# A change to a kernel

A Trainium2 kernel in Tile for eight cores. Each change is traced through the code before it is run; then its result is given, and at the end why.

## The inputs

From the reference program:

~~~python
D_MODEL = 1024
BATCH = 1
SEQ = 256
DEPTH = 2
GRID_W = 64
NA_HEADS = 8
NA_HEAD_DIM = 64
NA_WIDTH = NA_HEADS * NA_HEAD_DIM
NA_KH_MAX = 8
NA_KW = 16
FN_GROUPS = 8
FN_GROUP_DIM = 64
FN_WIDTH = FN_GROUPS * FN_GROUP_DIM
LRU_BLOCKS = 8
LRU_BLOCK_DIM = 64
LRU_WIDTH = LRU_BLOCKS * LRU_BLOCK_DIM
LRU_C = 8.0
CONV_W = 4
CONV_PAD_LEFT = 2
N_BRANCH = 3
BRANCH_WIDTH = 512
SPLITS = [NA_WIDTH, 2 * NA_WIDTH, 3 * NA_WIDTH, 3 * NA_WIDTH + FN_WIDTH,
          3 * NA_WIDTH + FN_WIDTH + LRU_WIDTH, 3 * NA_WIDTH + FN_WIDTH + 2 * LRU_WIDTH]
IN_COLS = 3 * NA_WIDTH + FN_WIDTH + 2 * LRU_WIDTH + N_BRANCH * D_MODEL
D_FF = 3 * D_MODEL
N_EXPERTS = 8
TOP_K = 2
D_FF_EXPERT = D_FF // TOP_K
N_DENSE = (DEPTH + 1) // 2
N_MOE = DEPTH // 2
RMS_EPS = 1e-6
kernel_name = 'hybrid_na_fnet_rglru_moe_encoder'
_drawn_inputs = setup_float32
def setup_float32(seed: int = 0) -> dict:
    key = jax.random.key(0)
    ks = jax.random.split(key, 24)
    f32 = jnp.float32
    def nrm(kk, shape, scale):
        return jax.random.normal(kk, shape, f32) * scale
    a_c = jax.random.uniform(ks[11], (DEPTH, 2, LRU_WIDTH), f32, 0.9, 0.999)
    a_base = a_c ** (1.0 / LRU_C)
    lru_lambda = jnp.log(a_base) - jnp.log1p(-a_base)
    return {
        'x': nrm(ks[0], (BATCH, SEQ, D_MODEL), 1.0),
        'norm_mix_g': 1.0 + nrm(ks[1], (DEPTH, D_MODEL), 0.02),
        'w_in': nrm(ks[2], (DEPTH, D_MODEL, IN_COLS), D_MODEL ** -0.5),
        'b_in': nrm(ks[3], (DEPTH, IN_COLS), 0.02),
        'na_rpb': nrm(ks[4], (DEPTH, NA_HEADS, 2 * NA_KH_MAX - 1, 2 * NA_KW - 1), 0.02),
        'conv_w': nrm(ks[5], (DEPTH, CONV_W, LRU_WIDTH), CONV_W ** -0.5),
        'conv_b': nrm(ks[6], (DEPTH, LRU_WIDTH), 0.02),
        'lru_wa': nrm(ks[7], (DEPTH, 2, LRU_BLOCKS, LRU_BLOCK_DIM, LRU_BLOCK_DIM), LRU_BLOCK_DIM ** -0.5),
        'lru_ba': nrm(ks[8], (DEPTH, 2, LRU_WIDTH), 0.02),
        'lru_wx': nrm(ks[9], (DEPTH, 2, LRU_BLOCKS, LRU_BLOCK_DIM, LRU_BLOCK_DIM), LRU_BLOCK_DIM ** -0.5),
        'lru_bx': nrm(ks[10], (DEPTH, 2, LRU_WIDTH), 0.02),
        'lru_lambda': lru_lambda,
        'w_branch': nrm(ks[12], (DEPTH, N_BRANCH, BRANCH_WIDTH, D_MODEL), BRANCH_WIDTH ** -0.5),
        'w_out': nrm(ks[13], (DEPTH, D_MODEL, D_MODEL), D_MODEL ** -0.5),
        'norm_ffn_g': 1.0 + nrm(ks[14], (DEPTH, D_MODEL), 0.02),
        'ffn_w_gu': nrm(ks[15], (N_DENSE, D_MODEL, 2 * D_FF), D_MODEL ** -0.5),
        'ffn_w_down': nrm(ks[16], (N_DENSE, D_FF, D_MODEL), D_FF ** -0.5),
        'router_w': nrm(ks[17], (N_MOE, D_MODEL, N_EXPERTS), D_MODEL ** -0.5),
        'moe_w_gu': nrm(ks[18], (N_MOE, N_EXPERTS, D_MODEL, 2 * D_FF_EXPERT), D_MODEL ** -0.5),
        'moe_w_down': nrm(ks[19], (N_MOE, N_EXPERTS, D_FF_EXPERT, D_MODEL), D_FF_EXPERT ** -0.5),
        'final_g': 1.0 + nrm(ks[20], (D_MODEL,), 0.02),
    }
def setup_float32(seed=0):
    import zlib
    import numpy as np
    out = dict(_drawn_inputs(seed))
    spreads = {}
    factors = {'na_rpb': 14.599, 'lru_ba': 26.001, 'lru_bx': 7.631, 'final_g': 8.692}
    for name, (base, spread) in spreads.items():
        noise = np.random.default_rng([zlib.crc32(name.encode()), seed]).standard_normal(out[name].shape)
        drawn = base * np.exp(spread * noise) if base else spread * noise
        out[name] = __import__('jax').numpy.asarray(drawn.astype(out[name].dtype))
    for name, factor in factors.items():
        out[name] = (out[name] * factor).astype(out[name].dtype)
    return out
def setup_inputs():
    return {k: jnp.asarray(v).astype(jnp.bfloat16) for k, v in setup_float32(0).items()}
~~~

## The kernel

This version passes the check below. Parts that the changes do not touch are left out, as marked.

~~~python
import contextlib
import numpy as np
import concourse.bass as bass
from concourse import mybir
BF = mybir.dt.bfloat16
F16 = mybir.dt.float16
F32 = mybir.dt.float32
ALU = mybir.AluOpType
AF = mybir.ActivationFunctionType
RG = [list(range(8))]
ALL = ("core_a", "core_b", "hbm")
CAP = 96
def input_shard_spec():
    return {
        "na_rpb": (None, ALL, None, None),
        "conv_w": (None, None, ALL),
        "conv_b": (None, ALL),
        "lru_wa": (None, None, ALL, None, None),
        "lru_wx": (None, None, ALL, None, None),
        "lru_ba": (None, None, ALL),
        "lru_bx": (None, None, ALL),
        "lru_lambda": (None, None, ALL),
# ... lines 23 to 45 left out
def kernel(tc, ins, outs):
    nc = tc.nc
    out = outs[0]
    T = _tables()
    dr = {k: nc.inline_tensor(v, name="tbl_" + k) for k, v in T.items()}
    pid = nc.partition_id()
    with contextlib.ExitStack() as es:
# ... lines 53 to 57 left out
        def W(shape, dt, name, tag=None):
            return wp.tile(shape, dt, name=name, tag=tag or name)
        def S(shape, dt, name, bufs=1, tag=None):
            return ap.tile(shape, dt, name=name, tag=tag or name, bufs=bufs)
        def PS(shape=(128, 512), dt=F32):
            return pp.tile(list(shape), dt, name="bank", tag="bank")
        es.enter_context(tc.manual_schedule(engines={mybir.EngineType.PE, mybir.EngineType.Pool}))
        sy, sc, ve, po, pe = nc.sync, nc.scalar, nc.vector, nc.gpsimd, nc.tensor
        def after(dma, inst):
            tc.add_manual_dep(dma.ins, inst.ins.name,
                              mybir.DependencyInfo(mybir.DependencyClass.Sync, mybir.DependencyReason.DATA))
        one16 = W([128, 128], F16, "one16")
        po.memset(one16[:], 1.0)
        identb = W([128, 128], BF, "identb")
        ident = W([128, 128], F16, "ident")
        def where(out_, in_, pattern, base, mult, op, fill=0.0):
            po.affine_select(out=out_, in_=in_, pattern=pattern, compare_op=op, fill=fill, base=base, channel_multiplier=mult)
        where(identb[:], one16[:], [[-1, 128]], 0, 1, ALU.is_equal)
        where(ident[:], one16[:], [[-1, 128]], 0, 1, ALU.is_equal)
        xt = S([128, 2, 1024], BF, "xt", tag="rcv")
        for h in range(2):
            sy.dma_start(out=xt[:, h], in_=ins["x"][0, h * 128:h * 128 + 128, :])
        gn = W([128, 2, 8], BF, "gn")
        sc.dma_start(out=gn[:], in_=ins["norm_mix_g"].rearrange("l (p s) -> p l s", s=8))
        wa = [W([128, 8, 7, 64], BF, f"wa{l}") for l in range(2)]
        wg = [W([128, 8, 3, 128], BF, f"wg{l}") for l in range(2)]
        wb, wo = {}, {}
        SEG = {"q": 0, "k": 1, "v": 2, "uf": 3, "ux": 4, "ug": 5}
        PLACE = [("ux", 0), ("q", 2), ("uf", 3), ("k", 4), ("ug", 5), ("v", 6)]
        win = [ins["w_in"][l].rearrange("(p s) c -> p s c", s=8) for l in range(2)]
        def load_wa(l, nm):
            pl = dict(PLACE)[nm]
            return sy.dma_start(out=wa[l][:, :, pl, :], in_=win[l][:, :, bass.ds(pid * 64 + SEG[nm] * 512, 64)])
        def load_wg(l, k):
            return sy.dma_start(out=wg[l][:, :, k, :], in_=win[l][:, :, bass.ds(pid * 128 + 3072 + k * 1024, 128)])
        def load_wb(l):
            wb[l] = W([128, 3, 4, 128], BF, f"wb{l}", tag="wb")
            return sy.dma_start(out=wb[l][:], in_=ins["w_branch"][l].rearrange("k (p s) c -> p k s c", s=4))
        def load_wo(l):
            wo[l] = W([128, 8, 128], BF, f"wo{l}", tag="wo")
            return sy.dma_start(out=wo[l][:], in_=ins["w_out"][l].rearrange("(p s) c -> p s c", s=8))
# ... lines 99 to 101 left out
        def load_lrp(j, nm):
            po.dma_start(out=lrp[:, j, :], in_=ins[nm].rearrange("l a d -> (a d) l"))
        load_lrp(0, "lru_lambda")
        for h in range(2):
            po.dma_start(out=cw[h * 64:h * 64 + 64], in_=ins["conv_w"].rearrange("l t d -> d l t"))
        braw = W([128, 2, 2, 64], BF, "braw")
        for j, nm in enumerate(("lru_wa", "lru_wx")):
            po.dma_start(out=braw[:, j], in_=ins[nm].rearrange("l a o c d -> (a o c) l d"))
        for j, nm in ((1, "lru_ba"), (2, "lru_bx")):
            load_lrp(j, nm)
# ... lines 112 to 120 left out
        def load_rb(l):
            return sy.dma_start(out=rb[:, l], in_=bass.AP(rpt, l * 465 + 4 * 31 - 48, [[1, 64], [31, 7], [1, 64]]))
# ... lines 123 to 158 left out
        def mgu_load(m, q, b):
            o = b * 1536 + m * 256
            return lambda: sy.dma_start(out=mgu[:, q * 4:q * 4 + 4, o:o + 256], in_=mgv[:, q * 4:q * 4 + 4, o:o + 256])
# ... lines 162 to 171 left out
        def mdn_load(e, i, n):
            def go():
                if e + i == 0:
                    t = [W([128, 6, 1024], BF, "mdna", tag="fgu"), W([128, 3, 1024], BF, "mdnb", tag="fdn"), W([128, 3, 1024], BF, "mdnc", tag="wg0")]
                    mdn.extend([(t[0], i) for i in range(6)] + [(t[1], i) for i in range(3)] + [(t[2], i) for i in range(3)])
                t, j = mdn[i]
                return sy.dma_start(out=t[:, j:j + n, e * 512:e * 512 + 512], in_=mdv[:, i:i + n, e * 512:e * 512 + 512])
            return go
        late += [mdn_load(e, i, n) for e in range(2) for i, n in ((0, 3), (3, 3), (6, 3), (9, 2), (11, 1))]
        late += [lambda: sy.dma_start(out=fg[:], in_=ins["final_g"][bass.ds(pid * 128, 128)].rearrange("(o c) -> o c", o=1).to_broadcast([128, 128]))]
        def release(n, inst):
            for _ in range(n):
                if late:
                    after(late.pop(0)(), inst)
# ... lines 186 to 197 left out
        def behind(second, first):
            tc.add_manual_dep(second.ins, first.ins.name,
                              mybir.DependencyInfo(mybir.DependencyClass.NoSync, mybir.DependencyReason.DATA))
        turn = [0]
        st = {}
        def entry(*dsts):
            turn[0] += 1
            cm = tc.collective(replica_groups=RG, shared_outs=list(dsts), sems=len(dsts), stream=("even", "odd")[turn[0] % 2])
            return cm, cm.__enter__()
        def bcast(*jobs, entered=None):
            cm, cc = entered or entry(*[j[0] for j in jobs])
            incs = []
            for i, (dst, src, pattern, sizes, form) in enumerate(jobs):
                incs.append(cc.remote_dma_broadcast_einops(dst, src, remote_sem=cc.sems[i], sizes=sizes, **{form: pattern}))
            for i, j in enumerate(jobs):
                cc.wait_inc(cc.sems[i], incs[i], acquire=[j[0]])
            cm.__exit__(None, None, None)
        def r_pow(ms, ims):
            rc = S([128, 2], F32, "rc")
            po.tensor_tensor(rc[:], ms[:], half[:], ALU.pow)
            return ms, rc, ims
        def r_diag(ms, rc, want_rms):
            dr_ = S([128, 2, 128], F16, "dr")
            for h in range(2):
                st["dr"] = ve.tensor_scalar(dr_[:, h, :], ident[:], rc[:, h:h + 1], None, ALU.mult)
            if not want_rms:
                return dr_, None
            rm_ = S([128, 2], F32, "rmsc")
            ve.tensor_tensor(rm_[:], ms[:], rc[:], ALU.mult)
            dm = S([128, 2, 128], F16, "dm")
            for h in range(2):
                st["dm"] = ve.tensor_scalar(dm[:, h, :], ident[:], rm_[:, h:h + 1], None, ALU.mult)
            return dr_, dm
        def r_spread(dr_):
            pr = PS()
            pe.matmul(pr[:, 0:256], one16[:], dr_[:].rearrange("p a b -> p (a b)"), start=True, stop=True)
            r = S([128, 256], F32, "r")
            sc.activation(r[:], pr[:, 0:256], AF.Copy)
            return pr, r
        def scaled(hown, gcol):
            hg = S([128, 256], F32, "hg")
            po.tensor_scalar(hg[:], hown[:], gcol[0], None, ALU.mult)
            return hg
        def residual(pds, hown, hg, gcol, n, mm, busy, meanwhile=None):
            hn = S([128, 256], F32, "hown", bufs=2)
            sso = S([128, 2], F32, "sso")
            xg = S([128, 2, 8, 128], F16, "xg", bufs=2)
            pss = PS()
            jobs = []
            sqs = []
            for t in range(2):
                mm(t)
                tok = slice(t * 128, t * 128 + 128)
                x16 = S([128, 128], F16, f"x16{t}", bufs=2)
                ix = ve.scalar_tensor_tensor(x16[:], pds[t][:, 0:128], gcol[1], hg[:, tok], ALU.mult, ALU.add)
                behind(ve.scalar_tensor_tensor(hn[:, tok], pds[t][:, 0:128], 0.5, hown[:, tok], ALU.mult, ALU.add), ix)
                sq = S([128, 128], BF, f"sqo{t}")
                sc.activation(sq[:], hn[:, tok], AF.Square)
                sqs.append(sq)
                jobs.append((xg[:, t], x16[:], "R (d s) f -> S (R d) s f", {"s": 8}, "repeat"))
            fill(busy, 4)
            fill(x16[:], 2, 128)
            for t in range(2):
                pe.matmul(pss[:, t:t + 1], sqs[t][:], ones[:, 0:1], start=True, stop=True)
            release(n, ve.tensor_scalar(sso[:], pss[:, 0:2], 1.0 / 1024, 1e-6 / 8, ALU.mult, ALU.add))
            ssa = S([128, 8, 2], F32, "ssa")
            jobs.append((ssa[:], sso[:], "R p f -> S p R f", None, "repeat"))
            bcast(*jobs)
            if meanwhile is not None:
                meanwhile()
                fill(x16[:], 2, 128)
            else:
                fill(x16[:], 12, 128)
            ms = S([128, 2], F32, "ms")
            ims = ve.tensor_reduce(ms[:], ssa[:].rearrange("p r h -> p h r"), axis=mybir.AxisListType.X, op=ALU.add)
            return xg, r_pow(ms, ims), hn
        scrap = pw.tile([128, 512], F32, name="scrap")
        def fill(src, n, w=256):
            for _ in range(n):
                pe.matmul(scrap[:, 0:w], ident[0:src.shape[0], :], src, start=True, stop=True)
        def mixer(l, xg, rcs, st, gcol, n0, n1, n2, n3, hook):
            w = wa[l]
            ms, rc, _ = rcs
            def half(ps, c0, t):
                for s in range(8):
                    lh = w[:, s, c0:c0 + 2, :].rearrange("p a b -> p (a b)")
                    i_ = pe.matmul(ps[:, t * 128:t * 128 + 128], lh, xg[:, t, s, :], start=(t == 0 and s == 0), stop=False)
                return i_
            def whole(ps, c0):
                for s in range(8):
                    lh = w[:, s, c0:c0 + 2, :].rearrange("p a b -> p (a b)")
                    i_ = pe.matmul(ps[:, 0:256], lh, xg[:, :, s, :], start=(s == 0), stop=False)
                return i_
            def close(ps, c0):
                lh = brep[:, l, c0:c0 + 2, :].rearrange("p a b -> p (a b)")
                for h in range(2):
                    pe.matmul(ps[:, h * 128:h * 128 + 128], lh, dm[:, h, :], start=False, stop=(h == 1))
            def value(h):
                for s in range(8):
                    pe.matmul(pv[:, h, 0:64], xg[:, h, s, :], w[:, s, 6, :], start=(h == 0 and s == 0), stop=False)
            def close_value():
                for h in range(2):
                    pe.matmul(pv[:, h, 0:64], dm[:, h, :], brep[:, l, 6, :], start=False, stop=(h == 1))
            def conv():
                pc = PS()
                for h, sl, fl in ((0, slice(2, 258), slice(0, 64)), (1, slice(256, 0, -1), slice(64, 128))):
                    ve.tensor_tensor(uxp[fl, sl], p3[fl, 0:256], r[fl], ALU.mult)
                for t in range(4):
                    pe.matmul(pc[:, 0:256], dg[:, l, t, :], uxp[:, t:t + 256], start=(t == 0), stop=(t == 3))
                return pc
            p3 = PS()
            p1 = PS()
            p2 = PS()
            pv = PS((128, 2, 256))
            if l == 0:
                drd, dm = rr0
                prep_bias(0)
                spin(6)
                release(n0, whole(p3, 0))
                pr, r = r_spread(drd)
                spin(3)
                close(p3, 0)
                whole(p1, 2)
                close(p1, 2)
                hook(0)
                pc = conv()
                hook(1)
            else:
                release(n0, half(p3, 0, 0))
                half(p1, 2, 0)
                half(p3, 0, 1)
                half(p1, 2, 1)
                drd, dm = r_diag(ms, rc, True)
                pr, r = r_spread(drd)
                close(p3, 0)
                close(p1, 2)
                whole(p2, 4)
                close(p2, 4)
                pc = conv()
            c = S([128, 256], F16, "c")
            qf = S([128, 256], F16, "qf")
            kg = S([128, 256], F16, "kg")
            prr = PS((128, 2, 256))
            pS = PS((128, 2, 256))
            def gates_in():
                for j in range(2):
                    pe.matmul(prr[:, j, :], bd[:, j, l, :], c[:], start=True, stop=True)
            def scores():
                for qt in range(2):
                    pe.matmul(pS[:, qt, :], qf[0:64, qt * 128:qt * 128 + 128], kg[0:64, :], start=True, stop=True)
            if l == 0:
                ic_ = ve.tensor_scalar(c[:], pc[:, 0:256], cbf[:, l:l + 1], None, ALU.add)
                gates_in()
                whole(p2, 4)
                close(p2, 4)
                behind(ve.tensor_tensor(qf[:], p1[:, 0:256], r[:], ALU.mult), ic_)
                ve.tensor_tensor(kg[:], p2[:, 0:256], r[:], ALU.mult)
                scores()
            else:
                ve.tensor_tensor(qf[:], p1[:, 0:256], r[:], ALU.mult)
                ve.tensor_tensor(kg[:], p2[:, 0:256], r[:], ALU.mult)
                ic_ = ve.tensor_scalar(c[:], pc[:, 0:256], cbf[:, l:l + 1], None, ALU.add)
                scores()
                gates_in()
            value(0)
            value(1)
            close_value()
            yAB = S([128, 4, 2, 256], F16, "yAB")
            yC = S([128, 4, 256], F16, "yC")
            ent = entry(yAB[:], yC[:])
            u = kg[64:128, :]
            u2 = S([128, 256], F32, "u2")
            sc.activation(u2[64:128], u, AF.Square, scale=0.044715 ** 0.5)
            tr = S([128, 256], F32, "tr")
            sc.activation(tr[:], prr[:, 0, :], AF.Tanh, scale=0.5, bias=lbh[:, 1, l:l + 1])
            a = S([128, 256], F32, "a")
            a2 = S([128, 256], F32, "a2")
            def decay():
                ia = sc.activation(a[:], tr[:], AF.Exp, scale=nsp4[:, l:l + 1], bias=nsp4[:, l:l + 1])
                po.tensor_tensor(a2[:], a[:], a[:], ALU.mult)
                return ia
            if l == 0:
                decay()
            vt = S([128, 2, 64], F16, "vt")
            sm = S([128, 2, 256], F32, "sm")
            mx = S([128, 2], F32, "mx")
            nm = S([128, 2], F32, "nm")
            pr_ = S([128, 2, 256], F16, "pr_")
            sums = S([128, 2], F32, "sums")
            for qt in range(2):
                j = 2 - 2 * qt
                ism = ve.tensor_tensor_reduce(sm[:, qt, :], pS[:, qt, :], bias8[:, l, j:j + 4, :].rearrange("p a b -> p (a b)"), 1.0, -3e38, ALU.add, ALU.max, mx[:, qt:qt + 1])
                if qt:
                    behind(ism, inm)
                inm = ve.tensor_scalar(nm[:, qt:qt + 1], mx[:, qt:qt + 1], -0.125, None, ALU.mult)
                iex = sc.activation(pr_[:, qt, :], sm[:, qt, :], AF.Exp, scale=0.125, bias=nm[:, qt:qt + 1], accum_out=sums[:, qt:qt + 1])
            behind(ve.scalar_tensor_tensor(u2[64:128], u2[64:128], 1.0, u, ALU.add, ALU.mult), inm)
            th = S([128, 256], F32, "th")
            if l:
                ia = decay()
                behind(ia, iex)
                iex = ia
            ith = sc.activation(th[:], tr[:], AF.Tanh, scale=sp4[:, l:l + 1], bias=sp4[:, l:l + 1])
            behind(ith, iex)
            tg = S([128, 256], F32, "tg")
            itg = sc.activation(tg[64:128], u2[64:128], AF.Tanh, scale=0.7978845608028654)
            behind(itg, ith)
            ti = S([128, 256], F32, "ti")
            behind(sc.activation(ti[:], prr[:, 1, :], AF.Tanh, scale=0.5, bias=lbh[:, 2, l:l + 1]), itg)
            pA = PS((128, 2, 256))
            for j, tail in enumerate((cds, ncds)):
                pe.matmul(pA[:, j, 0:128], qf[64:128, 0:128], cds[64:128, :], start=True, stop=False)
                pe.matmul(pA[:, j, 0:128], qf[64:128, 128:256], tail[64:128, :], start=False, stop=True)
            behind(ve.tensor_copy(vt[:], pv[:, :, 0:64]), inm)
            fa = S([128, 2, 128], F16, "fa")
            behind(ve.tensor_copy(fa[:], pA[:, :, 0:128]), inm)
            yab = S([64, 2, 256], F16, "yab")
            gs = S([128, 3, 256], F32, "gs")
            def gate(k, pg=None, span=range(8)):
                pg = pg or PS()
                for s in span:
                    pe.matmul(pg[:, 0:256], wg[l][:, s, k, :], xg[:, :, s, :], start=(s == 0), stop=(s == 7))
                return pg, lambda: ve.tensor_tensor(gs[:, k, :], pg[:, 0:256], r[:], ALU.mult)
            _, gate0 = gate(0)
            p16 = S([128, 2, 256], F16, "p16")
            for qt in range(2):
                ve.reciprocal(sums[:, qt:qt + 1], sums[:, qt:qt + 1])
                ip = ve.tensor_scalar(p16[:, qt, :], pr_[:, qt, :], sums[:, qt:qt + 1], None, ALU.mult)
            pB = PS()
            for o in range(2):
                for j in range(2):
                    pe.matmul(pB[0:64, o:256:2], fa[:, o, j * 64:j * 64 + 64], seq[:, j, o, :], start=(j == 0), stop=(j == 1))
            iy1 = ve.tensor_copy(yab[:, 1, :], pB[0:64, 0:256])
            behind(iy1, ip)
            pT = PS((128, 2, 256), F16)
            for qt in range(2):
                for kt in range(2):
                    pe.transpose(pT[:, kt, qt * 128:qt * 128 + 128], p16[:, qt, kt * 128:kt * 128 + 128], ident[:])
            pg1, _ = gate(1, span=range(6))
            pTs = S([128, 2, 256], F16, "pTs")
            for kt in range(2):
                ip = ve.tensor_scalar(pTs[:, kt, :], pT[:, kt, :], rc[:, kt:kt + 1], None, ALU.mult)
                behind(ip, iy1)
            iom = ve.scalar_tensor_tensor(om[:, 1:256], a2[:, 1:256], 1.0, th[:, 1:256], ALU.add, ALU.mult)
            behind(iom, ip)
            py = PS()
            for kt in range(2):
                pe.matmul(py[0:64, 0:256], vt[:, kt, :], pTs[:, kt, :], start=(kt == 0), stop=(kt == 1))
            mul = S([128, 256], F32, "mul")
            imul = sc.activation(mul[:], om[:], AF.Sqrt, scale=0.25)
            warm = S([1, 1], F32, "warm")
            iw = sc.activation(warm[:], cbf[0:1, 0:1], AF.Tanh)
            behind(iw, imul)
            _, gate1 = gate(1, pg1, range(6, 8))
            ic = S([128, 256], F32, "ic")
            iic = ve.scalar_tensor_tensor(ic[:], ti[:], 1.0, c[:], ALU.add, ALU.mult)
            behind(iic, iom)
            iy2 = ve.tensor_copy(yab[:, 0, :], py[0:64, 0:256])
            behind(iy2, iic)
            bt = S([128, 256], F32, "bt")
            ibt = ve.tensor_tensor(bt[:], mul[:], ic[:], ALU.mult)
            behind(ibt, iy2)
            hs = S([128, 256], F16, "hs")
            ihs = ve.tensor_tensor_scan(hs[:], a[:], bt[:], 0.0, ALU.mult, ALU.add)
            gl = S([128, 256], F32, "gl")
            behind(ve.scalar_tensor_tensor(gl[64:128], tg[64:128], 1.0, u, ALU.add, ALU.mult), ihs)
            _, gate2 = gate(2)
            pH = PS()
            pe.matmul(pH[64:128, 0:256], ii[:, 0, :], hs[:], start=True, stop=False)
            pe.matmul(pH[64:128, 0:256], ii[:, 1, :], hs[:, ::-1], start=False, stop=True)
            yc = S([128, 256], F16, "yc")
            iyc = ve.tensor_tensor(yc[64:128], pH[64:128, 0:256], gl[64:128], ALU.mult)
            release(n1, iyc)
            ig0 = gate0()
            behind(ig0, iyc)
            ig1 = gate1()
            behind(ig1, ig0)
            behind(gate2(), ig1)
            st["yc"] = iyc
            hook(2)
            bcast((yAB[:], yab[:], "R (d s) b f -> S (R d) s b f", {"s": 4}, "repeat"),
                  (yC[:], yc[64:128], "R (d s) f -> S (R d) s f", {"s": 4}, "repeat"), entered=ent)
            hg = scaled(st["hown"], gcol())
            gt = S([128, 3, 256], F16, "gt")
            for k in range(3):
                behind(sc.activation(gt[:, k, :], gs[:, k, :], AF.Tanh, scale=0.5, bias=bgh[:, l, k:k + 1]), iw)
            fill(hs[:], 6)
            pk = [PS((128, 4, 128)) for t in range(2)]
            pk2 = [PS() for t in range(2)]
            mall = S([128, 2, 8, 128], F16, "mall")
            m = S([128, 2, 3, 128], F16, "m")
            toks = [slice(t * 128, t * 128 + 128) for t in range(2)]
            def branch(t, k):
                for s in range(4):
                    rhs = yC[:, s, toks[t]] if k == 2 else yAB[:, s, k, toks[t]]
                    dst = pk2[t][:, 0:128] if k == 2 else pk[t][:, k, :]
                    pe.matmul(dst, wb[l][:, k, s, :], rhs, start=(s == 0), stop=(s == 3))
            for t in range(2):
                branch(t, 0)
                branch(t, 1)
            branch(0, 2)
            branch(1, 2)
            def gated(t):
                return ve.scalar_tensor_tensor(m[:, t, 0:2], gt[:, 0:2, toks[t]], 1.0, pk[t][:, 0:2, :], ALU.add, ALU.mult)
            def gated2(t):
                return ve.scalar_tensor_tensor(m[:, t, 2], gt[:, 2, toks[t]], 1.0, pk2[t][:, 0:128], ALU.add, ALU.mult)
            def add(t, k):
                return ve.tensor_tensor(m[:, t, 0, :], m[:, t, 0, :], m[:, t, k, :], ALU.add)
            im = gated(0)
            for step in (lambda: gated(1), lambda: add(0, 1), lambda: gated2(0), lambda: add(1, 1), lambda: add(0, 2), lambda: gated2(1), lambda: add(1, 2)):
                nxt = step()
                behind(nxt, im)
                im = nxt
            jobs = [(mall[:, t], m[:, t, 0, :], "R (d s) f -> S (R d) s f", {"s": 8}, "repeat") for t in range(2)]
            release(n2, im)
            bcast(*jobs)
            fill(m[:, 0, 0, :], 20, 128)
            pds = [PS() for t in range(2)]
            def mm(t):
                for s in range(8):
                    pe.matmul(pds[t][:, 0:128], wo[l][:, s, :], mall[:, t, s, :], start=(s == 0), stop=(s == 7))
            return residual(pds, st["hown"], hg, gcol(), n3, mm, hs[:])
        ssum = S([128, 2], F32, "ssum")
        sqj = S([128, 1024], BF, "sqj", tag="part")
        sqk = S([128, 1024], BF, "sqk", tag="mall")
        isq = sc.activation(sqj[:], xt[:, 0, :], AF.Square, accum_out=ssum[:, 0:1])
        ve.tensor_tensor_reduce(sqk[:], xt[:, 1, :], xt[:, 1, :], 1.0, 0.0, ALU.mult, ALU.add, ssum[:, 1:2])
        ms0 = S([128, 2], F32, "ms")
        rcs0 = r_pow(ms0, ve.tensor_scalar(ms0[:], ssum[:], 1.0 / 1024, 1e-6, ALU.mult, ALU.add))
        xg = S([128, 2, 8, 128], F16, "xg", bufs=2)
        def spin(n):
            for _ in range(n):
                pe.matmul(scrap[:, 0:128], ones[:], ones[:], start=True, stop=True)
        spin(24)
        SB = ((0, 1, 2), (3, 4, 5), (6, 7))
        pxs = [PS((128, 4, 2, 128), BF) for _ in SB]
        for h in range(2):
            for px, ss_ in zip(pxs, SB):
                for k, s in enumerate(ss_):
                    pe.transpose(px[:, k, h, :], xt[:, h, s:1024:8], identb[:])
        spin(2)
        for b, (px, ss_) in enumerate(zip(pxs, SB)):
            for k, s in enumerate(ss_):
                if b == 0 or s == 6:
                    behind(sc.activation(xg[:, :, s, :], px[:, k], AF.Copy, scale=gnf[:, s:s + 1]), isq)
                else:
                    ie = ve.tensor_scalar(xg[:, :, s, :], px[:, k], gnf[:, s:s + 1], None, ALU.mult)
                    behind(ie, rcs0[2])
                    if s == 5:
                        behind(ve.tensor_copy(wa[0][:, :, 1, :], wa[0][:, :, 0, :]), ie)
        ab = W([128, 2], F32, "ab")
        sp4 = W([128, 2], F32, "sp4")
        nsp4 = W([128, 2], F32, "nsp4")
        sv = W([128, 2], F32, "sv")
        def softplus_head():
            ve.scalar_tensor_tensor(ab[:], lrp[:, 0, :], -1.0, lrp[:, 0, :], ALU.mult, ALU.min)
            ve.tensor_scalar(sp4[:], lrp[:, 0, :], -4.0, 0.0, ALU.mult, ALU.max)
            ew = W([128, 2], F32, "ew")
            sc.activation(ew[:], ab[:], AF.Exp)
            den = W([128, 2], F32, "den")
            behind(ve.tensor_scalar(den[:], ew[:], 2.0, None, ALU.add), st["dm"])
            return ew, den
        def softplus_tail(ew, den):
            ve.reciprocal(den[:], den[:])
            ve.tensor_tensor(sv[:], ew[:], den[:], ALU.mult)
            s2 = W([128, 2], F32, "s2")
            ve.tensor_tensor(s2[:], sv[:], sv[:], ALU.mult)
            poly = W([128, 2], F32, "poly")
            ve.tensor_scalar(poly[:], s2[:], 1.0 / 13, None, ALU.mult)
            for cc in (11, 9, 7, 5, 3):
                ve.scalar_tensor_tensor(poly[:], poly[:], 1.0 / cc, s2[:], ALU.add, ALU.mult)
            ve.scalar_tensor_tensor(poly[:], poly[:], 1.0, sv[:], ALU.add, ALU.mult)
            ve.scalar_tensor_tensor(sp4[:], poly[:], 8.0, sp4[:], ALU.mult, ALU.add)
            ve.tensor_scalar(nsp4[:], sp4[:], -1.0, None, ALU.mult)
        rr0 = r_diag(rcs0[0], rcs0[1], True)
        softplus_tail(*softplus_head())
        cwf = W([128, 2, 4], F16, "cwf")
        po.tensor_copy(cwf[0:64], cw[0:64])
        po.tensor_copy(cwf[64:128], cw[64:128, :, ::-1])
        dg = W([128, 2, 4, 128], F16, "dg")
        def make_dg(l, eng):
            return eng.tensor_tensor(dg[:, l], ident[:].rearrange("p (o c) -> p o c", o=1).to_broadcast([128, 4, 128]),
                                     cwf[:, l, :].rearrange("p (t o) -> p t o", o=1).to_broadcast([128, 4, 128]), ALU.mult)
        make_dg(0, po)
        for a in range(2):
            po.tensor_copy(bd[a * 64:a * 64 + 64, :, :, a * 64:a * 64 + 64], braw[a * 64:a * 64 + 64])
        where(flip[:], one16[0:64, 0:64], [[1, 64]], -63, 1, ALU.is_equal)
        cbf = W([128, 2], F32, "cbf")
        po.tensor_copy(cbf[:], cb[:])
        lbh = W([128, 3, 2], F32, "lbh")
        po.tensor_scalar(lbh[:], lrp[:], 0.5, None, ALU.mult)
        bgh = W([128, 2, 3], F32, "bgh")
        brep = W([128, 2, 7, 64], BF, "brep")
        bias8 = W([128, 2, 6, 64], F32, "bias8")
        def prep_bias(l):
            pb = PS()
            for nm, pl in PLACE + [("ux", 1)]:
                pe.matmul(pb[:, pl * 64:pl * 64 + 64], ones[0:1, :], brow[0:1, l, SEG[nm], :], start=True, stop=True)
            sc.activation(brep[:, l].rearrange("p a b -> p (a b)"), pb[:, 0:448], AF.Copy)
        def prep_rpb(l):
            prb = PS((128, 8, 64))
            for h in range(2):
                pe.matmul(prb[h * 64:h * 64 + 64, 0:6, :].rearrange("p a b -> p (a b)"), flip[:], rb[:, l, 1 - h:7 - h, :].rearrange("p a b -> p (a b)"), start=True, stop=True)
            ve.scalar_tensor_tensor(bias8[:, l], prb[:, 0:6, :], 8.0, msk[:].rearrange("p (o c) -> p o c", o=1).to_broadcast([128, 6, 64]), ALU.mult, ALU.add)
        gow = W([128, 2, 2], F32, "gow")
        goh = W([128, 2, 2], F32, "goh")
        def hook0(i):
            if i == 0:
                po.tensor_scalar(ii[:].rearrange("p a b -> p (a b)"), ident[:], 0.5, None, ALU.mult)
                po.memset(msk[:], 0.0)
                for h in range(2):
                    ph = slice(h * 64, h * 64 + 64)
                    where(msk[ph, 0:48], msk[ph, 0:48], [[1, 48]], 8, -1, ALU.is_ge, -1e30)
                    where(msk[ph, 16:64], msk[ph, 16:64], [[-1, 48]], -8, 1, ALU.is_gt, -1e30)
                po.tensor_scalar(ncds[:], cds[:], -1.0, None, ALU.mult)
            elif i == 1:
                prep_rpb(0)
            else:
                hown = S([128, 256], F32, "hown", bufs=2)
                px = PS((128, 4, 256), BF)
                for h in range(2):
                    pe.transpose(px[:, 0, h * 128:h * 128 + 128], xt[:, h, bass.ds(pid * 128, 128)], identb[:])
                behind(ve.tensor_copy(hown[:], px[:, 0, :]), st["yc"])
                po.tensor_copy(gow[:], gor[:])
                po.tensor_scalar(goh[:], gor[:], 0.5, None, ALU.mult)
                po.tensor_scalar(bgh[:], bgr[:], 0.5, None, ALU.mult)
                st["hown"] = hown
        xg, rcs, hown = mixer(0, xg, rcs0, st, lambda: (gow[:, 0, 0:1], goh[:, 0, 0:1]), 1, 3, 2, 8, hook0)
        ms, rc, _ = rcs
        acts = []
        jobs = []
        pgu = {}
        for i in range(3):
            pgu[i] = [PS((128, 2, 256)) for _ in range(1 + i // 2)]
            for t in range(2):
                for j in range(2):
                    for s in range(8):
                        if i == 0:
                            pe.matmul(pgu[0][0][:, j, t * 128:t * 128 + 128], fgu[:, s, j, i:384:3], xg[:, t, s, :],
                                      start=(t == 0 and j == 0 and s == 0), stop=(t == 1 and j == 1 and s == 7))
                        elif i == 2:
                            pe.matmul(pgu[2][t][:, j, 0:128], fgu[:, s, j, i:384:3], xg[:, t, s, :],
                                      start=(j == 0 and s == 0), stop=(j == 1 and s == 7))
                        elif t:
                            pe.matmul(pgu[1][0][:, j, :], fgu[:, s, j, i:384:3], xg[:, :, s, :],
                                      start=(j == 0 and s == 0), stop=(j == 1 and s == 7))
            if i == 0:
                pr, r = r_spread(r_diag(ms, rc, False)[0])
                where(lt[:], one16[:], [[1, 128]], 0, -1, ALU.is_gt)
                gcol = (gow[:, 1, 1:2], goh[:, 1, 1:2])
                hg = scaled(hown, gcol)
                po.iota(iota[:], pattern=[[1, 288]], base=0, channel_multiplier=0, allow_small_or_imprecise_dtypes=True)
            gu = S([128, 2, 256], F16, "gu", bufs=2)
            tg = S([128, 256], F16, "tgf", bufs=2)
            gg = S([128, 256], F16, "gg", bufs=2)
            act = S([128, 256], F16, f"act{i}")
            aall = S([128, 8, 256], F16, f"aall{i}", tag=("part", "rcv", "mall")[i])
            acts.append(aall)
            for tok in ((slice(0, 256),) if i < 2 else (slice(0, 128), slice(128, 256))):
                n = tok.stop - tok.start
                igu = ve.tensor_tensor(gu[:, :, tok], pgu[i][tok.start // 128][:, :, 0:n], r[:, tok].rearrange("p (o c) -> p o c", o=1).to_broadcast([128, 2, n]), ALU.mult)
                if i or tok.start:
                    behind(igu, im)
                sc.activation(tg[:, tok], gu[:, 0, tok], AF.Tanh, scale=0.5)
                ve.scalar_tensor_tensor(gg[:, tok], tg[:, tok], 1.0, gu[:, 0, tok], ALU.add, ALU.mult)
                im = ve.tensor_tensor(act[:, tok], gg[:, tok], gu[:, 1, tok], ALU.mult)
                jobs.append((aall[:, :, tok], act[:, tok], "R p f -> S p R f", None, "repeat"))
# ... lines 665 to 668 left out
        def down(i, t):
            for s in range(8):
                pe.matmul(pds[t][:, 0:128], fdn[:, s, i, :], acts[i][:, s, t * 128:t * 128 + 128], start=(i == 0 and s == 0), stop=(i == 2 and s == 7))
# ... lines 672 to 674 left out
        def mm(t):
            if t:
                down(1, 1)
            down(2, t)
        def next_layer():
            prep_bias(1)
            prep_rpb(1)
            behind(make_dg(1, ve), im)
            behind(ve.tensor_copy(wa[1][:, :, 1, :], wa[1][:, :, 0, :]), im)
# ... lines 684 to 692 left out
        for h in range(2):
            for s in range(8):
                im = pe.matmul(pl[h][:, 0:8], xg[:, h, s, :], rw[:, s, :], start=(s == 0), stop=(s == 7))
            for q in range(2):
                pt = PS((128, 4, 256), F16)
                for s in range(4):
                    pe.transpose(pt[:, s, 0:128], xg[:, h, 4 * q + s, :], ident[:])
                if not (h and q):
                    sc.activation(xtok[:, h, 4 * q:4 * q + 4], pt[:, :, 0:128], AF.Copy)
            ve.tensor_tensor_reduce(lo[:, h, :], pl[h][:, 0:8], oh[:, h, :], 1.0, 0.0, ALU.mult, ALU.add, own[:, h:h + 1])
            imx = ve.max(m8[:, h, :], pl[h][:, 0:8])
# ... lines 704 to 713 left out
        pe.matmul(ppos[:, 2:3], ones[:], mk[:, 1:2], start=False, stop=True)
        fill(xg[:, 0, 0:2, :].rearrange("p a b -> p (a b)"), 10)
        pos = S([128, 2], F32, "pos")
        ve.tensor_copy(pos[:], ppos[:, 0:2])
# ... lines 718 to 722 left out
        def combine():
            behind(ve.tensor_scalar(d[:], own[:], 2.0, None, ALU.mult), st["pg"])
            ve.tensor_tensor(d[:], d[:], m8[:, :, 0], ALU.subtract)
            ve.tensor_tensor(d[:], d[:], m8[:, :, 1], ALU.subtract)
            ve.tensor_tensor(d[:], d[:], rc[:], ALU.mult)
            sc.activation(d[:], d[:], AF.Tanh, scale=0.5)
            ve.tensor_scalar(d[:], d[:], 0.25, 0.25, ALU.mult, ALU.add)
            ve.tensor_tensor(d[:], d[:], mk[:], ALU.mult)
        def gather(c0):
# ... lines 732 to 738 left out
            for b in range(2):
# ... lines 740 to 744 left out
                if b:
                    sc.activation(xsel[:, 4:8, :], pxs[:, :, 0:CAP], AF.Copy)
                else:
                    ve.tensor_copy(xsel[:, 0:4, :], pxs[:, :, 0:CAP])
            return xsel
        def scatter_matrix(c0, tag="pct"):
            pcw = S([128, 2, CAP], F16, "pcw")
            ppc = PS((128, 1024), F16)
            for h in range(2):
                ve.tensor_scalar(pcw[:, h, :], iota[:, c0:c0 + CAP], pos[:, h:h + 1], d[:, h:h + 1], ALU.is_equal, ALU.mult)
                pe.transpose(ppc[0:CAP, h * 128:h * 128 + 128], pcw[:, h, :], ident[:])
            pct = S([128, 256], F16, "pct", tag=tag)
            ve.tensor_copy(pct[0:CAP], ppc[0:CAP, 0:256])
            return pct
        def expert_up(xsel, tag="ae"):
            ae = S([128, 12, CAP], F16, "ae", tag=tag)
            for m in range(6):
# ... lines 762 to 766 left out
                t = S([128, 2, CAP], F16, "te", bufs=2)
                sc.activation(t[:], pm[:, 0:2, 0:CAP], AF.Tanh, scale=0.5)
                g2 = S([128, 2, CAP], F16, "g2", bufs=2)
                ve.scalar_tensor_tensor(g2[:], t[:], 1.0, pm[:, 0:2, 0:CAP], ALU.add, ALU.mult)
                ve.tensor_tensor(ae[:, 2 * m:2 * m + 2, :], g2[:], pm[:, 2:4, 0:CAP], ALU.mult)
            return ae
        def expert_down(ae, pct, put):
            pys = [PS() for _ in range(4)]
            yes = []
            def col(e, span):
                for i in span:
                    t, j = mdn[i]
                    for q in range(2):
                        o = e * 512 + q * 256
                        pe.matmul(pys[2 * e + q][0:CAP, 0:256], ae[:, i, :], t[:, j, o:o + 256], start=(i == 0), stop=(i == 11))
            def evict(e):
                ye = S([128, 512], F16, "ye", bufs=2)
                sc.activation(ye[0:CAP, 0:256], pys[2 * e][0:CAP, 0:256], AF.Copy)
                ve.tensor_copy(ye[0:CAP, 256:512], pys[2 * e + 1][0:CAP, 0:256])
                yes.append(ye)
            def spread(e):
                for h in range(2):
                    pq = PS()
                    pe.matmul(pq[:], pct[0:CAP, h * 128:h * 128 + 128], yes[e][0:CAP, :], start=True, stop=True)
                    put(e, h, pq)
# ... lines 792 to 800 left out
        h16 = S([128, 256], F16, "h16")
        po.tensor_copy(h16[:], hown[:])
        pz = scrap
        zo = S([128, 128], F32, "zo")
        pe.matmul(pz[:, 128:256], h16[:, 128:256], ident[:], start=True, stop=True)
        sc.activation(zo[:], pz[:, 128:256], AF.Copy)
        ae = expert_up(xsel)
        pct = scatter_matrix(0)
        parts = S([128, 8, 2, 128], F16, "parts")
        rcm = S([128, 8, 256], F16, "rcm", tag="rcv")
        def cols(t):
            return t[:].rearrange("p (a b) -> p a b", b=128)
        def put_copy(e, h, pq):
            if h:
                sc.activation(parts[:, 4 * e:4 * e + 4, h, :], cols(pq), AF.Copy)
            else:
                ve.tensor_copy(parts[:, 4 * e:4 * e + 4, h, :], cols(pq))
        pe.matmul(pz[:, 0:128], h16[:, 0:128], ident[:], start=True, stop=False)
        ET = mybir.EngineType
        n_own = nc.values_load(cnt[0:1, 0:1], engines=[ET.PE, ET.Activation, ET.DVE, ET.Pool, ET.SP], min_val=0, max_val=256)
        def put_add(e, h, pq):
            ve.tensor_tensor(parts[:, 4 * e:4 * e + 4, h, :], cols(pq), parts[:, 4 * e:4 * e + 4, h, :], ALU.add)
        with tc.If(n_own > CAP, preferred_fallthrough_block=False) as arm:
# ... lines 824 to 830 left out
            for _ in range(12):
                pe.matmul(pad[:, 0:128], ident[:], ident[:], start=True, stop=True)
        with arm.Else():
            expert_down(ae, pct, put_copy)
        bcast((rcm[:], parts[:].rearrange("p s h d -> p s (h d)"), "R p S f -> S p R f", None, "rearrange"))
        for q in range(8):
            pe.matmul(pz[:, 0:128], ident[:], rcm[:, q, 0:128], start=False, stop=(q == 7))
        zt = S([128, 4, 128], F16, "zt")
        z1 = S([128, 128], F32, "z1")
# ... lines 840 to 845 left out
        zf = S([128, 2, 128], F16, "zf")
        sc.activation(zz[:, 0, :], pz[:, 0:128], AF.Square, scale=1.0 / 32, accum_out=zs[:, 0:1])
        iz = ve.tensor_tensor_reduce(zz[:, 1, :], z1[:], z1[:], 1.0 / 1024, 0.0, ALU.mult, ALU.add, zs[:, 1:2])
        behind(ve.tensor_tensor(zf[:, 0, :], pz[:, 0:128], fg[:], ALU.mult), iz)
# ... lines 850 to 862 left out
        zr = S([128, 2], F32, "zr")
        po.tensor_tensor(zr[:], zm[:], half[:], ALU.pow)
        for h in range(2):
            cc.wait_inc(cc.sems[1 + h], incs[1 + h], acquire=[zall[:, h]])
            ve.tensor_scalar(fin[:, h, 0:6], zall[:, h, 0:6], zr[:, h:h + 1], None, ALU.mult)
            sc.activation(fin[:, h, 6:8], zall[:, h, 6:8], AF.Copy, scale=zr[:, h:h + 1])
            sy.dma_start(out=ov[h, :, 0:768], in_=fin[:, h, 0:6].rearrange("p r d -> p (r d)"))
        sc.dma_start(out=ov[:, :, 768:1024].rearrange("h p f -> p h f"), in_=fin[:, :, 6:8].rearrange("p h r d -> p h (r d)"))
        cm.__exit__(None, None, None)
~~~

## The check

Each version is built for the chip and then run in the instruction-level simulator with its race detector on. The run must end, and the outputs must be finite and agree with the reference within bounds. A version can fail by a data race, a semaphore race, a deadlock, NaN or inf, wrong values, a read of memory that it has not written, or a refusal by the build. The simulator fills memory that was never written with NaN and refuses most reads of bytes that still belong to an earlier tile. Tile gives a tile its slot at its first write; tiles of one tag take their slots in the order in which the code first writes them, while other ready work may be reordered; a deadlock over slots is found when the kernel is built.

## Change 1, to the kernel above

~~~diff
--- before.py
+++ after.py
@@ -400,10 +400,8 @@
             ith = sc.activation(th[:], tr[:], AF.Tanh, scale=sp4[:, l:l + 1], bias=sp4[:, l:l + 1])
             behind(ith, iex)
             tg = S([128, 256], F32, "tg")
-            itg = sc.activation(tg[64:128], u2[64:128], AF.Tanh, scale=0.7978845608028654)
-            behind(itg, ith)
             ti = S([128, 256], F32, "ti")
-            behind(sc.activation(ti[:], prr[:, 1, :], AF.Tanh, scale=0.5, bias=lbh[:, 2, l:l + 1]), itg)
+            behind(sc.activation(ti[:], prr[:, 1, :], AF.Tanh, scale=0.5, bias=lbh[:, 2, l:l + 1]), ith)
             pA = PS((128, 2, 256))
             for j, tail in enumerate((cds, ncds)):
                 pe.matmul(pA[:, j, 0:128], qf[64:128, 0:128], cds[64:128, :], start=True, stop=False)
@@ -422,45 +420,46 @@
             p16 = S([128, 2, 256], F16, "p16")
             for qt in range(2):
                 ve.reciprocal(sums[:, qt:qt + 1], sums[:, qt:qt + 1])
-                ip = ve.tensor_scalar(p16[:, qt, :], pr_[:, qt, :], sums[:, qt:qt + 1], None, ALU.mult)
+                ip16 = ve.tensor_scalar(p16[:, qt, :], pr_[:, qt, :], sums[:, qt:qt + 1], None, ALU.mult)
+            pT = PS((128, 2, 256), F16)
+            for qt in range(2):
+                for kt in range(2):
+                    pe.transpose(pT[:, kt, qt * 128:qt * 128 + 128], p16[:, qt, kt * 128:kt * 128 + 128], ident[:])
             pB = PS()
             for o in range(2):
                 for j in range(2):
                     pe.matmul(pB[0:64, o:256:2], fa[:, o, j * 64:j * 64 + 64], seq[:, j, o, :], start=(j == 0), stop=(j == 1))
-            iy1 = ve.tensor_copy(yab[:, 1, :], pB[0:64, 0:256])
-            behind(iy1, ip)
-            pT = PS((128, 2, 256), F16)
-            for qt in range(2):
-                for kt in range(2):
-                    pe.transpose(pT[:, kt, qt * 128:qt * 128 + 128], p16[:, qt, kt * 128:kt * 128 + 128], ident[:])
             pg1, _ = gate(1, span=range(6))
             pTs = S([128, 2, 256], F16, "pTs")
             for kt in range(2):
                 ip = ve.tensor_scalar(pTs[:, kt, :], pT[:, kt, :], rc[:, kt:kt + 1], None, ALU.mult)
-                behind(ip, iy1)
+                if kt == 0:
+                    behind(ip, ip16)
             iom = ve.scalar_tensor_tensor(om[:, 1:256], a2[:, 1:256], 1.0, th[:, 1:256], ALU.add, ALU.mult)
             behind(iom, ip)
+            iy1 = ve.tensor_copy(yab[:, 1, :], pB[0:64, 0:256])
+            behind(iy1, iom)
             py = PS()
             for kt in range(2):
                 pe.matmul(py[0:64, 0:256], vt[:, kt, :], pTs[:, kt, :], start=(kt == 0), stop=(kt == 1))
             mul = S([128, 256], F32, "mul")
             imul = sc.activation(mul[:], om[:], AF.Sqrt, scale=0.25)
-            warm = S([1, 1], F32, "warm")
-            iw = sc.activation(warm[:], cbf[0:1, 0:1], AF.Tanh)
+            iw = sc.activation(tg[64:128], u2[64:128], AF.Tanh, scale=0.7978845608028654)
             behind(iw, imul)
             _, gate1 = gate(1, pg1, range(6, 8))
             ic = S([128, 256], F32, "ic")
-            iic = ve.scalar_tensor_tensor(ic[:], ti[:], 1.0, c[:], ALU.add, ALU.mult)
-            behind(iic, iom)
+            po.scalar_tensor_tensor(ic[:], ti[:], 1.0, c[:], ALU.add, ALU.mult)
             iy2 = ve.tensor_copy(yab[:, 0, :], py[0:64, 0:256])
-            behind(iy2, iic)
+            behind(iy2, iy1)
             bt = S([128, 256], F32, "bt")
             ibt = ve.tensor_tensor(bt[:], mul[:], ic[:], ALU.mult)
             behind(ibt, iy2)
             hs = S([128, 256], F16, "hs")
             ihs = ve.tensor_tensor_scan(hs[:], a[:], bt[:], 0.0, ALU.mult, ALU.add)
             gl = S([128, 256], F32, "gl")
-            behind(ve.scalar_tensor_tensor(gl[64:128], tg[64:128], 1.0, u, ALU.add, ALU.mult), ihs)
+            ig0 = gate0()
+            behind(ig0, ihs)
+            behind(ve.scalar_tensor_tensor(gl[64:128], tg[64:128], 1.0, u, ALU.add, ALU.mult), ig0)
             _, gate2 = gate(2)
             pH = PS()
             pe.matmul(pH[64:128, 0:256], ii[:, 0, :], hs[:], start=True, stop=False)
@@ -468,10 +467,8 @@
             yc = S([128, 256], F16, "yc")
             iyc = ve.tensor_tensor(yc[64:128], pH[64:128, 0:256], gl[64:128], ALU.mult)
             release(n1, iyc)
-            ig0 = gate0()
-            behind(ig0, iyc)
             ig1 = gate1()
-            behind(ig1, ig0)
+            behind(ig1, iyc)
             behind(gate2(), ig1)
             st["yc"] = iyc
             hook(2)
@@ -481,7 +478,7 @@
             gt = S([128, 3, 256], F16, "gt")
             for k in range(3):
                 behind(sc.activation(gt[:, k, :], gs[:, k, :], AF.Tanh, scale=0.5, bias=bgh[:, l, k:k + 1]), iw)
-            fill(hs[:], 6)
+            fill(hs[:], 4)
             pk = [PS((128, 4, 128)) for t in range(2)]
             pk2 = [PS() for t in range(2)]
             mall = S([128, 2, 8, 128], F16, "mall")
~~~

### Trace

1. The hunks, in order:
 - Hunk 1: the early `tg` Tanh goes. `ti` is now put behind `ith`.
 - Hunk 2a: the last `p16` handle is renamed `ip16`. `pT` (tag `bank`) is declared and written before `pB`.
 - Hunk 2b: `pTs` for `kt == 0` goes behind `ip16`. `iy1` (`yab[:, 1, :]`) goes behind `iom`.
 - Hunk 2c: `warm` goes. `iw` is now the Tanh that writes `tg[64:128]`.
 - Hunk 2d: `ic` moves from `ve` to `po`. `iy2` goes behind `iy1`.
 - Hunk 2e: `gate0()` moves ahead of `gl`, behind `ihs`, and `gl` goes behind `ig0`.
 - Hunk 3: `ig1` goes behind `iyc`. Hunk 4: `fill(hs[:], 6)` becomes 4.

2. Names. `itg` had two uses, its own `behind` and the one on `ti`; both lines are rewritten. `iic` had two uses, its own and the one on `iy2`; both are rewritten. `ip16` is bound in the `qt` loop and read in the `kt` loop after it. `iy1` is now bound after `iom` and read only by `behind(iy2, iy1)` later. `ig0` is bound before the `gl` line and no longer read after `iyc`. `gate0` comes from `_, gate0 = gate(0)`, ahead of its new call. `iw` still exists for the `gt` loop. No printed line reads `warm`. Every name resolves.

3. `tg`. Does anything read it before the moved write? Its sole reader in the mixer is `gl[64:128]` from `tg[64:128]`, which comes after the new activation in the code. The later FFN tile uses tag `tgf`. The new write covers partitions 64 to 127, the same rows that are read. Its input `u2[64:128]` is written by the Square, then by the in-place `scalar_tensor_tensor`, and has no later writer in the layer. Tag `u2` has one buffer; layer 1's first write waits for layer 0's Tanh, whose chain needs nothing from layer 1. The values are as before.

4. ACT order. The chain is `iex`, (`ia` for l=1), `ith`, `ti`, then `imul`, then `iw`, then the three `gt` activations. `imul` needs `om`, and `iom` needs `a2` and `th` and is put behind the `pTs` instruction for kt=1. `th` comes from `ith`, ahead of `imul`. `tr` is complete before `ia` and `ith`, which read it. Could dropping `itg` expose a wrong activation table? The Trainium skill page on activation LUTs says that the compiler back end puts a load before each activation that needs one, so only time depends on this order.

5. PE order, which is manual and therefore program order. The new run is: `pA` matmuls, gate 0 (8), four `pT` transposes, four `pB` matmuls, gate 1 s=0..5, `py`, gate 1 s=6..7, gate 2, `pH`.
 The transposes wait for `p16`: both halves come from `pr_` and `sums`, made by ACT Exp from `sm`, which reads `pS`. None of that needs `pB`. The `pB` matmuls wait for `fa`, whose only order edge is behind `inm`, itself ahead of the qt=1 half of `p16`. Hence no wait from `p16` back to a later PE instruction.

6. Does the DVE chain close a loop with PE? Edges: `ip16` → `pTs` kt=0; `pTs` kt=1 → `iom` → `iy1` → `iy2` → `ibt` → `ihs` → `ig0` → `gl`. `pTs` kt=0 has data from `pT` and `rc`. `iom` reads `a2` and `th`. `iy1` reads `pB`, which PE issues before gate 1 and does not hold behind `iom`. `iy2` reads `py`, whose matmuls need `pTs` and `vt`; neither needs `iy1`. `pTs` kt=1 has no `behind` edge to kt=0, but `py` reads both through tracked data and `iom` follows kt=1. `ig0` reads `pg0`, done long before. `iyc` needs `pH`, and `pH` needs `hs`. Acyclic.

7. PSUM slots. The pool's `bufs` line is left out. With `scrap` holding one of eight banks, at most seven remain for `bank`.
 Layer 0 first writes are: pb 1, p3 2, pr 3, p1 4, pc 5, prb 6, prr 7, p2 8, pS 9, pv 10, pA 11, pg0 12, pT 13, pB 14, pg1 15, py 16, pg2 17, pH 18, px 19.
 At `pT` the live ones can be prr, pS, pv, pA, pg0 and pT: six. At `pB` there are at most seven, and by then `p16` is done, so `pS` was read. `prr` is released by `ti`, which waits for ACT work, `lbh` and `prr` itself. `pv` and `pA` are released by `vt` and `fa`.
 At `py`: pg0, pT, pB, pg1, py. `pB` now lives longer, until `iy1` behind `iom`. At `pg2`: pg0, pB, pg1, py, pg2, with `pT` freed by `pTs`. At `pH`: pg0, pg1, pg2, pH, since `hs` comes after `iy1` and `iy2`.
 Before the change `pg0` lived past `iyc`; now it goes before it.

8. Would a strict seven-slot rotation change that? pT reuses prb's slot, pB prr's, pg1 p2's, py pS's, pg2 pv's, pH pA's, px pg0's. Each release is shown above not to depend on the waiter, except those of `prb` and `p2`, whose reads make `bias8` and `kg`, which `p16` needs and so do not depend on it either. `pk` and `pk2` (20 to 23) reuse pT, pB, pg1 and py. `pg1` is released by `ig1` behind `iyc`, and `iyc` needs `pH` and `gl`. Layer 1 has the same tail without px; its `p3`, `p1`, `p2`, `pc` are consumed before `value(0)` matters. No slot cycle appears.

9. PSUM contents. `pT` is F16, 2×256×2 = 1,024 bytes in one bank; the transposes overwrite, in aligned runs of 128. `pB` has its own bank: o=0 finishes j=0,1 before the o=1 start clears bits, and columns `o:256:2` are disjoint. The split gate 1 group keeps its bank while `py` uses another, so no `start` clears its bits. Cross-engine bank access is ordered by tracked dependencies.

10. `ic` on Pool. Operands: `ti` F32 SBUF, scalar 1.0, `c` F16 SBUF, output `ic` F32 SBUF, all [128, 256] from partition 0. No operand is in PSUM, which Pool could not touch. Is a two-operation scalar-tensor-tensor accepted from this engine? The printed kernel only issues `tensor_tensor`, `tensor_scalar` and others there. The Trainium skill does not say it is refused, nor that it is allowed; this remains the open legality risk.

11. Ordering of `ic`. Pool is manual: `a2`, then `ic`, then hook(2)'s copies and `scaled`. In layer 1 `decay` issues `a2` before it too. `ti` needs only `prr`, `lbh` and `ith`. So `ic` cannot block `a2`, and `iom` does not wait for it. `bt` on DVE reads `ic` through a cross-engine tracked wait. `c` was written by DVE before `gates_in`; its next overwrite is in layer 1 and is tracked. Each Q7 core handles its own partitions, and no operand crosses them. `ent` was entered ahead of `a2` already, so Pool work inside that span is not new. The broadcast needing `yab` and `yc` is issued after `ic`.

12. `gs`, `gl`, fills. `gs[:, 0]` is written before `gt` reads it, and layer 0's `gt` reads precede layer 1's write by tracking. `gl` still precedes `iyc`. `yab` gets both halves before the broadcast: `iy1` then `iy2`. `release(n1, iyc)` keeps its anchor and count. Two fewer fills touch only `scrap[:, 0:256]`, whose value there is not read.

13. Weighing. No step yields a fault. The riskiest new access is `po.scalar_tensor_tensor(ic[:], ti[:], 1.0, c[:], ...)`, whose data is closed by the tracked read in `ibt` and by Pool's acyclic order; its engine legality is the residual doubt. The second risk is `pB` living until `iom`, closed by the count of at most seven. The forecast is a pass, with a build refusal as the next possibility.

Verdict before the run: it passes the check (chance of passing: 83 in 100).

### Result

The version was refused by the build.

~~~text
ValueError: I-505: Engine Pool is invalid for TensorScalarPtr instruction. Must be DVE. A scalar_tensor_tensor runs only on the Vector engine (DVE), and the compiler refuses the program. Use nc.vector.scalar_tensor_tensor
~~~

## Trying a fix

Step 10 left this fault open as the engine legality of `ic` on Pool: the message refuses engine Pool for the TensorScalarPtr form of `po.scalar_tensor_tensor(ic[:], ti[:], 1.0, c[:], ...)`. To keep the product on Pool, a repair must form `(ti + 1) * c` from operations Pool accepts; `tensor_scalar` and `tensor_tensor` keep the move off DVE.

~~~diff
--- before.py
+++ after.py
@@ -449,5 +449,6 @@
             _, gate1 = gate(1, pg1, range(6, 8))
             ic = S([128, 256], F32, "ic")
-            po.scalar_tensor_tensor(ic[:], ti[:], 1.0, c[:], ALU.add, ALU.mult)
+            po.tensor_scalar(ic[:], ti[:], 1.0, None, ALU.add)
+            po.tensor_tensor(ic[:], ic[:], c[:], ALU.mult)
             iy2 = ve.tensor_copy(yab[:, 0, :], py[0:64, 0:256])
             behind(iy2, iy1)
~~~

Both operations are issued from Pool elsewhere in the kernel, and no other printed `po` line uses the refused form. The second reads what the first wrote on the same partitions, which Tile tracks, and `ibt` waits for the second. No tile or slot is added. The remaining risks are the F32 by F16 product on Pool and a slot cycle from the reordered tail that the refusal hid; the trace's count speaks against the latter, so a pass is likely. Chance of passing: 86 in 100.

The patched version passed the check.

The run confirms that the build accepts the `po.tensor_scalar` and `po.tensor_tensor` pair and that the outputs stay within bounds; the patched version was not run on a chip. The patch cures the fault and keeps `ic` on Pool with the rest of change 1. It gives up the single fused instruction: Pool now issues two, the second waiting for the first. Putting the line back on `ve`, as the message suggests, would also meet the rule; forming the product on Pool is needed only to keep it off the Vector engine. No other printed line needs the same repair.

## Why change 1 failed

The rule comes from the build's message: a `scalar_tensor_tensor` runs on the Vector engine and nowhere else. It is a rule about the instruction and its engine, so the SBUF placement, shapes and dtypes of `ic`, `ti` and `c` could not have saved the line.

Before the change the product was issued as `ve.scalar_tensor_tensor`, like every other printed one, and that alone protected it.

On a chip. The build refuses this version, so no program exists and nothing reaches a chip.

The trace in hindsight. Step 10 reached the right instruction and asked the right question, then left it as "the open legality risk", and step 13 forecast a pass without a fact in its favour. The evidence was in its own observation: Pool is given `tensor_tensor`, `tensor_scalar` and other calls, while every printed `scalar_tensor_tensor` of the passing kernel is on `ve`. This was the one new pairing of operation and engine in the diff and deserved most of the weight. That pattern is a strong hint, not a proof; the message gives the rule.

Step 8's strict seven-slot rotation used a bank count whose `bufs` line is not printed, and step 7's counts of live banks are set against the same assumption. The patched version built and ran to its end with the same tile order, so no slot deadlock arose, but that does not confirm the counts. Step 7's lists at `py` and `pg2` also leave out `prr`, which nothing on the path to those matmuls forces `ti` to have read; with it they are six each, still under seven.

Step 4 places `ti` ahead of `imul`, but no edge joins the two, and ACT is not among the manually scheduled engines; of the two Tanh results `th` and `ti`, only `th`, from `ith`, is forced ahead of `imul`, through `om`.

Step 11's claims about Pool order and partitions were made for an instruction that was never built. The pair in its place has the same inputs and output and stands at the same point of Pool's order, and the patched version passed with it; that bears out the placement, not the refused form.

To carry over. When a change only swaps the engine prefix of a call, settle whether that engine has that instruction before tracing its data; here `scalar_tensor_tensor` builds on the Vector engine only, although `tensor_tensor` and `tensor_scalar` stand on Pool in the passing kernel.
